# A change to a kernel

A Trainium2 kernel in Tile. Each change is traced through the code before it is run; then its result is given, and at the end why.

## The inputs

From the reference program:

~~~python
D_MODEL = 1024
BATCH = 1
SEQ = 512
DEPTH = 1
CHUNK = 64
N_PREV_CHUNKS = 8
HEAD_DIM = 64
N_HEADS_A = 8
REL_CLIP = 128
N_HEADS_B = 8
N_KV_B = 2
N_IDX_HEADS = 8
IDX_DIM = 64
TOPK_MAX = 256
Q_BLOCK = 128
ROPE_THETA = 500000.0
ROT_DIM = HEAD_DIM // 4
D_FF = 2816
EPS = 1e-6
WIDTH_A = N_HEADS_A * HEAD_DIM
WIDTH_B = N_HEADS_B * HEAD_DIM
WIDTH_KV_B = N_KV_B * HEAD_DIM
SPLIT_SIZES = (WIDTH_A, WIDTH_A, WIDTH_A,
               WIDTH_B, WIDTH_KV_B, WIDTH_KV_B,
               N_IDX_HEADS * IDX_DIM, IDX_DIM,
               N_IDX_HEADS,
               D_MODEL, D_MODEL)
D_IN = sum(SPLIT_SIZES)
N_MIXERS = 2
SB_HEADS = 16
SB_HEAD_DIM = D_MODEL // SB_HEADS
LRU_WIDTH = D_MODEL
LRU_BLOCKS = 16
LRU_BLOCK_W = LRU_WIDTH // LRU_BLOCKS
LRU_C = 8.0
CONV_W = 4
NORM_EPS = 1e-6
_drawn_inputs = setup_inputs
def setup_inputs(seed=0):
    out = dict(first_inputs(seed))
    for name, value in second_inputs(seed + 1).items():
        if name != "x":
            out[name + "_2"] = value
    return out
def setup_inputs(seed=0):
    import zlib
    import numpy as np
    out = dict(_drawn_inputs(seed))
    spreads = {}
    factors = {'n1_g': 4.362,
     'n2_g': 4.548,
     'rel_bias': 4.402,
     'n3_g': 6.512,
     'l0_ff1_norm_2': 6.249,
     'l0_mix_norm_2': 4.459,
     'l0_sb_q_norm_2': 8.0,
     'l0_sb_k_norm_2': 8.0,
     'l0_ff2_norm_2': 8.0}
    for name, (base, spread) in spreads.items():
        noise = np.random.default_rng([zlib.crc32(name.encode()), seed]).standard_normal(out[name].shape)
        drawn = base * np.exp(spread * noise) if base else spread * noise
        out[name] = __import__('jax').numpy.asarray(drawn.astype(out[name].dtype))
    for name, factor in factors.items():
        out[name] = (out[name] * factor).astype(out[name].dtype)
    return out
~~~

## The kernel

This version passes the check below.

~~~python
from contextlib import ExitStack
import numpy as np
import concourse.bass as bass
import concourse.tile as tile
from concourse import mybir
from concourse._compat import with_exitstack
F32 = mybir.dt.float32
F32R = mybir.dt.float32r
AF = mybir.ActivationFunctionType
OP = mybir.AluOpType
PSUM = bass.MemoryType.PSUM
P = 128
S = 512
D = 1024
KD = 8
DFF = 2816
NF = 22
EPS = 1e-6
NEG = -1e30
TAKEN = -3e38
T_QI, T_KI, T_QA, T_KA, T_QB, T_KB, T_GA, T_GB = 0, 4, 5, 9, 13, 17, 18, 26
N_T = 34
VCOLS = 648
VH = 324
G_N1, G_N2, G_N3, G_NF, G_F1, G_MX, G_F2 = range(7)
class Flow:
    def __init__(self):
        self.t = 0
        self.due = []
        self.dense = None
    def at(self, delay, fn):
        self.due.append((self.t + delay, fn))
    def fire(self):
        while True:
            now = [d for d in self.due if d[0] <= self.t]
            if not now:
                return
            self.due = [d for d in self.due if d[0] > self.t]
            for _, fn in now:
                fn()
    def pull(self, n):
        for _ in range(n):
            got = 0 if self.dense is None else next(self.dense, 0)
            self.t += 1
            self.fire()
            if got == 0:
                self.dense = None
            if got != 1:
                return False
        return True
    def settle(self):
        while self.due:
            self.t += 1
            self.fire()
@with_exitstack
def block_kernel(ctx: ExitStack, tc: tile.TileContext, a, out):
    nc = tc.nc
    dve, act, pe, pool = nc.vector, nc.scalar, nc.tensor, nc.gpsimd
    consts = ctx.enter_context(tc.tile_pool(name="consts", bufs=1))
    wpool = ctx.enter_context(tc.tile_pool(name="wpool", bufs=3))
    slots = ctx.enter_context(tc.tile_pool(name="slots", bufs=NSLOT))
    small = ctx.enter_context(tc.tile_pool(name="small", bufs=12))
    psum = ctx.enter_context(tc.tile_pool(name="psum", bufs=8, space=PSUM))
    if MANUAL is not None:
        ctx.enter_context(tc.manual_schedule(**MANUAL))
    def sl(dt=F32):
        return slots.tile([P, S], dt, name="sl", tag="sl")
    def bank():
        return psum.tile([P, S], F32, name="ps", tag="ps")
    plan = []
    for n in range(2 * NF):
        plan.append((a["f1_in"][n], 1024))
    def out_chunks(w):
        for m in range(KD):
            for k0, nk in ((0, 8), (8, 8), (16, 6)):
                plan.append((w[m][:, k0 * P:(k0 + nk) * P], nk * P))
    def v_chunks(w, half):
        for c0, nk in ((0, 3), (3, 3), (6, 2)):
            plan.append((w[half][:, c0 * VH:(c0 + nk) * VH], nk * VH))
    def sv_chunks(half):
        for c in range(4):
            plan.append((a["sb_v"][half][:, c * 1024:(c + 1) * 1024], 1024))
    out_chunks(a["f1_out"])
    v_chunks(a["mix_v"], 0)
    for n in MIX_HEAD:
        plan.append((a["mix_t"][n], 1024))
    v_chunks(a["mix_v"], 1)
    for n in MIX_BODY:
        plan.append((a["mix_t"][n], 1024))
    for m in range(KD):
        plan.append((a["br"][m][:, :512], 512))
    for m in range(KD):
        plan.append((a["br"][m][:, 512:], 512))
    for m in range(KD):
        plan.append((a["w_out"][m], 1024))
    for n in range(2 * NF):
        plan.append((a["f2_in"][n], 1024))
    out_chunks(a["f2_out"])
    for n in range(2 * NF):
        plan.append((a["f3_in"][n], 1024))
    out_chunks(a["f3_out"])
    for kind, n in SB_ORDER:
        if kind == "v":
            sv_chunks(n)
        else:
            plan.append((a["sb_qk"][n], 1024))
            plan.append((a["sb_qk"][8 + n], 1024))
    for m in range(KD):
        plan.append((a["sb_o"][m], 1024))
    for n in range(2 * NF):
        plan.append((a["f4_in"][n], 1024))
    out_chunks(a["f4_out"])
    raws, ready, taken = [], [], [0]
    def load_ahead(most=SPLIT_AHEAD + RAW_BUFS):
        while len(raws) < len(plan) and len(raws) < taken[0] + most:
            src, n = plan[len(raws)]
            raw = wpool.tile([P, 1024], F32, name="wraw", tag="wraw", bufs=RAW_BUFS)
            nc.sync.dma_start(raw[:, :n], src)
            raws.append(raw)
    def split_ahead(most=SPLIT_AHEAD):
        while len(ready) < len(plan) and len(ready) < taken[0] + most:
            c = len(ready)
            raw, n = raws[c], plan[c][1]
            wh = wpool.tile([P, 1024], F32R, name="wh", tag="wh", bufs=SPLIT_AHEAD + 1)
            wl = wpool.tile([P, 1024], F32R, name="wl", tag="wl", bufs=SPLIT_AHEAD + 1)
            act.activation(wh[:, :n], raw[:, :n], AF.Copy)
            dve.tensor_tensor(wl[:, :n], raw[:, :n], wh[:, :n].bitcast(F32), op=OP.subtract)
            ready.append((wh, wl))
            raws[c] = None
            load_ahead()
    def weight(src, n):
        c = taken[0]
        assert str(plan[c][0]) == str(src) and plan[c][1] == n, (c, plan[c], src)
        got = ready[c]
        ready[c] = None
        taken[0] = c + 1
        load_ahead()
        return got
    def split(x):
        h = sl(F32R)
        l = sl(F32R)
        act.activation(h, x, AF.Copy)
        dve.tensor_tensor(l, x, h.bitcast(F32), op=OP.subtract)
        return h, l
    def mm3(ps, wh, wl, xh, xl, start, stop):
        pe.matmul(ps, wh, xh, start=start, stop=False)
        pe.matmul(ps, wh, xl, start=False, stop=False)
        pe.matmul(ps, wl, xh, start=False, stop=stop)
    x = [consts.tile([P, S], F32, name=f"x{k}") for k in range(KD)]
    gains = consts.tile([P, 58], F32, name="gains")
    nc.scalar.dma_start(gains, a["gains"])
    load_ahead(1)
    for k in range(KD):
        nc.sync.dma_start(x[k], a["x"][k])
    load_ahead()
    cmat = consts.tile([P, 4 * P], F32, name="cmat")
    nc.scalar.dma_start(cmat, a["cmat"])
    ones = cmat[:, 0:P]
    ident = cmat[:, P:2 * P]
    later = cmat[:, 2 * P:3 * P]
    halves = cmat[:, 3 * P:4 * P]
    act.preload_act_table_set("natural_log_exp_and_others")
    def gain(n, k):
        return gains[:, n * 8 + k:n * 8 + k + 1]
    epst = consts.tile([P, 1], F32, name="epst")
    dve.memset(epst, EPS)
    def rsqrt(out_t, ps, scale):
        y = sl()
        act.activation(y, ps, AF.Ln, scale=scale, bias=epst)
        act.activation(y, y, AF.Exp, scale=-0.5)
        t = sl()
        dve.scalar_tensor_tensor(t, y, -0.5 * scale, y, op0=OP.mult, op1=OP.mult)
        dve.scalar_tensor_tensor(t, ps, EPS / scale, t, op0=OP.add, op1=OP.mult)
        dve.scalar_tensor_tensor(out_t, t, 1.5, y, op0=OP.add, op1=OP.mult)
    class Norm:
        def __init__(self):
            self.acc = None
        def add(self, t, scale=1.0):
            if self.acc is None:
                self.acc = sl()
                act.activation(self.acc, t, AF.Square, scale=scale)
            else:
                sq = sl()
                act.activation(sq, t, AF.Square, scale=scale)
                dve.tensor_tensor(self.acc, self.acc, sq, op=OP.add)
        def total(self):
            ps = bank()
            pe.matmul(ps, ones, self.acc, start=True, stop=True)
            return ps
        def rstd(self):
            ps = self.total()
            act.preload_act_table_set("natural_log_exp_and_others")
            r = sl()
            rsqrt(r, ps, 1.0 / D)
            return r
    def scaled_split(t, g):
        h = sl(F32R)
        l = sl(F32R)
        act.activation(h, t, AF.Copy, scale=g)
        dve.scalar_tensor_tensor(l, t, g, h.bitcast(F32), op0=OP.mult, op1=OP.subtract)
        return h, l
    def proj(ps, src, n, xs, k0=0, total=KD):
        wh, wl = weight(src, n)
        nk = n // P
        for k in range(nk):
            c = slice(k * P, (k + 1) * P)
            mm3(ps, wh[:, c], wl[:, c], xs[k0 + k][0], xs[k0 + k][1], k0 + k == 0, k0 + k == total - 1)
            if k == nk - 1:
                split_ahead()
            yield 1
    def run(g):
        for _ in g:
            pass
    def ffn(xs, rstd, w_in, w_out, done, lag=2, at=0):
        hid = []
        rs = None
        wait = []
        def finish(pg, pu):
            g = sl()
            dve.tensor_tensor(g, pg, rs, op=OP.mult)
            act.activation(g, g, AF.Silu)
            dve.tensor_tensor(g, pu, g, op=OP.mult)
            hid.append(split(g))
        for f in range(NF):
            pg, pu = bank(), bank()
            run(proj(pg, w_in[2 * f], 1024, xs))
            run(proj(pu, w_in[2 * f + 1], 1024, xs))
            wait.append((pg, pu))
            if f == at:
                rs = rstd()
            if f + 1 >= lag:
                for w in wait:
                    finish(*w)
                wait = []
        for m in range(KD):
            ps = bank()
            for k0, nk in ((0, 8), (8, 8), (16, 6)):
                run(proj(ps, w_out[m][:, k0 * P:(k0 + nk) * P], nk * P, hid, k0, NF))
            t = sl()
            dve.scalar_tensor_tensor(t, ps, 0.5, rs, op0=OP.mult, op1=OP.mult)
            dve.tensor_tensor(x[m], x[m], t, op=OP.add)
            done(m)
    norm = Norm()
    xs = []
    split_ahead(1)
    for k in range(KD):
        xs.append(scaled_split(x[k], gain(G_N1, k)))
    split_ahead()
    for k in range(KD):
        norm.add(x[k])
    later_r = consts.tile([P, P], F32R, name="later_r")
    dve.tensor_copy(later_r, later)
    ones_r = consts.tile([P, P], F32R, name="ones_r")
    dve.tensor_copy(ones_r, ones)
    cc = consts.tile([P, KD], F32, name="cc")
    dve.tensor_tensor(cc, gains[:, G_NF * 8:G_NF * 8 + 8], gains[:, G_F1 * 8:G_F1 * 8 + 8], op=OP.mult)
    qg = consts.tile([P, 1], F32, name="qg")
    dve.tensor_scalar(qg, gains[:, 56:57], 0.125, None, op0=OP.mult)
    adm = consts.tile([P, P], F32, name="adm")
    pool.memset(adm, 0.0)
    pool.memset(adm[0:64, 64:128], NEG)
    nrm2 = Norm()
    hs = []
    def done1(m):
        nrm2.add(x[m])
        hs.append(scaled_split(x[m], gain(G_N2, m)))
    ffn(xs, norm.rstd, a["f1_in"], a["f1_out"], done1, lag=3, at=1)
    F = Flow()
    cs = [sl(), sl()]
    nc.scalar.dma_start(cs[0], a["rope"][0])
    nc.scalar.dma_start(cs[1], a["rope"][1])
    turned = [sl(), sl(), sl()]
    for t in turned:
        pool.memset(t, 0.0)
    def column_of(r, out_c):
        pt = bank()
        for b in range(4):
            pe.transpose(pt[:, b * P:(b + 1) * P], r[:, b * P:(b + 1) * P], ident)
        for b in range(4):
            dve.tensor_copy(out_c[:, b:b + 1], pt[:, b * P:b * P + 1])
    rcol = consts.tile([P, 4], F32, name="rcol")
    state = {}
    T = {}
    def evac(ps, scale=1.0):
        t = sl()
        if scale == 1.0:
            dve.tensor_tensor(t, ps, state["r"], op=OP.mult)
        else:
            dve.scalar_tensor_tensor(t, ps, scale, state["r"], op0=OP.mult, op1=OP.mult)
        return t
    def rope(t, n):
        r = turned.pop(0)
        turned.append(r)
        for b in (0, 64):
            nc.scalar.dma_start(r[b:b + 8, :], t[b + 8:b + 16, :])
            nc.scalar.dma_start(r[b + 8:b + 16, :], t[b:b + 8, :])
        def finish():
            u = sl()
            dve.tensor_tensor(u, r, cs[1], op=OP.mult)
            dve.tensor_tensor(t, t, cs[0], op=OP.mult)
            dve.tensor_tensor(t, t, u, op=OP.add)
            F.at(STACK_LAG, stack)
        def stack():
            if n == T_KI:
                T[n] = split(t)
            elif n == T_KB:
                T[n] = stack_k(t, LOW), stack_k(t, HIGH)
            else:
                T[n] = stack_q(t, LOW), stack_q(t, HIGH)
        F.at(ROPE_LAG, finish)
    def t_tile(n):
        ps = bank()
        yield from proj(ps, a["mix_t"][n], 1024, hs)
        def finish():
            scale = 0.125 if n < T_KI or T_QA <= n < T_KA or T_QB <= n < T_KB else 1.0
            t = evac(ps, scale)
            if n <= T_KI or T_QB <= n <= T_KB:
                F.at(2, lambda: rope(t, n))
            elif T_QA <= n < T_QB:
                F.at(2, lambda: stack_a(t, n))
            else:
                T[n] = t
        F.at(1, finish)
    def stack_a(t, n):
        f = stack_q if n < T_KA else stack_k
        T[n] = f(t, LOW), f(t, HIGH)
    vab = [sl() for _ in range(4)]
    vb = consts.tile([P, 4, 136], F32, name="vb")
    wsc = consts.tile([P, 4, 8], F32, name="wsc")
    def v_tile(half):
        pv = [bank() for _ in range(4)]
        for c0, nk in ((0, 3), (3, 3), (6, 2)):
            wh, wl = weight(a["mix_v"][half][:, c0 * VH:(c0 + nk) * VH], nk * VH)
            for b in range(4):
                for k in range(nk):
                    kk = c0 + k
                    hh, hl = hs[kk][0][:, b * P:(b + 1) * P], hs[kk][1][:, b * P:(b + 1) * P]
                    c = slice(k * VH, (k + 1) * VH)
                    pe.matmul(pv[b][:, :VH], hh, wh[:, c], start=kk == 0, stop=False)
                    pe.matmul(pv[b][:, :VH], hh, wl[:, c], start=False, stop=False)
                    pe.matmul(pv[b][:, :VH], hl, wh[:, c], start=False, stop=kk == KD - 1)
                if b == 3:
                    split_ahead()
                yield 1
        def finish():
            for b in range(4):
                r = rcol[:, b:b + 1]
                if half == 0:
                    dve.tensor_scalar(vb[:, b, :], pv[b][:, :136], r, None, op0=OP.mult)
                    dve.tensor_scalar(vab[b][:, :VH - 136], pv[b][:, 136:VH], r, None, op0=OP.mult)
                else:
                    dve.tensor_scalar(vab[b][:, VH - 136:], pv[b][:, :VH], r, None, op0=OP.mult)
            if half == 0:
                dve.tensor_scalar(wsc, vb[:, :, 128:136], 8.0 ** -0.5, None, op0=OP.mult)
        if half == 0:
            state["r"] = nrm2.rstd()
            F.at(6, lambda: column_of(state["r"], rcol))
            F.at(7, finish)
        else:
            F.at(1, finish)
    def head_dense():
        yield from v_tile(0)
        for n in MIX_HEAD:
            yield from t_tile(n)
    ga = {}
    oa, ob = [None] * 4, [None] * 4
    def body_dense():
        yield from v_tile(1)
        for n in MIX_BODY:
            yield from t_tile(n)
        for m in range(KD):
            ps = bank()
            yield from proj(ps, a["br"][m][:, :512], 512, oa, 0, 4)
            def finish(ps=ps, m=m):
                t = sl()
                act.copy(t, ps)
                ga[m] = t
            F.at(1, finish)
    bmask = [adm, None, None, None]
    def scores():
        rl = {}
        items = [(i, h) for i in (3, 2, 1) for h in range(8)]
        def add(i, h, t):
            n = (i + 1) * P
            dve.scalar_tensor_tensor(bmask[i][:, :n], t[:, :n], wsc[:, i, h:h + 1], bmask[i][:, :n],
                                     op0=OP.mult, op1=OP.add)
        prev = None
        for i, h in items:
            n = (i + 1) * P
            if h == 0:
                bmask[i] = sl()
                pool.memset(bmask[i][:, :n], 0.0)
                pool.memset(bmask[i][0:64, n - 64:n], NEG)
            ps = bank()
            mm_pair(ps, T[T_QI + h // 2][h % 2], T[T_KI], i)
            t = sl()
            act.activation(t[:, :n], ps[:, :n], AF.Relu)
            if prev is not None:
                add(*prev)
            prev = (i, h, t)
            yield 1
        add(*prev)
        yield 1
    def topk():
        for i in (1, 2, 3):
            n = (i + 1) * P
            sc = bmask[i]
            for _ in range(16):
                m8 = small.tile([P, 8], F32, name="m8")
                dve.max(m8, sc[:, :n])
                yield 1
                dve.match_replace(sc[:, :n], m8, sc[:, :n], TAKEN)
                yield 1
            dve.tensor_scalar(sc[:, :n], sc[:, :n], 0.5 * TAKEN, NEG, op0=OP.is_gt, op1=OP.mult)
            yield 1
    def attention(items):
        live = {}
        def front(t, g):
            score, add, v_of, i, emit = items[t]
            n = (i + 1) * P
            ps = bank()
            score(ps, i, g)
            s = sl()
            mx = small.tile([P, 1], F32, name="mx")
            sm = small.tile([P, 1], F32, name="sm")
            dve.tensor_tensor_reduce(s[:, :n], ps[:, :n], add(i, g), -1.0, 3e38, OP.add, OP.min, mx)
            act.activation(s[:, :n], s[:, :n], AF.Exp, bias=mx, scale=-1.0, accum_out=sm)
            live[t, g] = (s, sm)
        def norm_(t, g):
            s, sm = live[t, g]
            n = (items[t][3] + 1) * P
            dve.reciprocal(sm, sm)
            act.activation(s[:, :n], s[:, :n], AF.Copy, scale=sm)
        def turn(t, g):
            s, _ = live[t, g]
            i = items[t][3]
            pt = bank()
            for j in range(i + 1):
                pe.transpose(pt[:, j * P:(j + 1) * P], s[:, j * P:(j + 1) * P], ident)
            st = sl()
            act.copy(st[:, :(i + 1) * P], pt[:, :(i + 1) * P])
            live[t, g] = st
        def back(ts):
            po = bank()
            for b, t in enumerate(ts):
                _, _, v_of, i, _ = items[t]
                for j in range(i + 1):
                    for g, hr in enumerate((LOW, HIGH)):
                        pe.matmul(po[hr, b * P:(b + 1) * P], v_of(j)[:, hr], live[t, g][:, j * P:(j + 1) * P],
                                  start=j == 0, stop=j == i)
            for b, t in enumerate(ts):
                items[t][4](po[:, b * P:(b + 1) * P], items[t][3])
                del live[t, 0], live[t, 1]
        nt = len(items)
        for t in range(nt + BACK + 1):
            for g in range(2):
                if t < nt:
                    front(t, g)
                if TURN <= t < nt + TURN:
                    turn(t - TURN, g)
                if g and t >= BACK and (t - BACK) % 2:
                    back((t - BACK - 1, t - BACK))
                for _ in range(TOPK_STEP):
                    next(tk, 0)
                yield 1
                if t < nt:
                    norm_(t, g)
    def emitter(store, n):
        box = {"n": 0}
        def emit(po, i):
            if not box["n"]:
                box["o"] = sl()
            act.copy(box["o"][:, i * P:(i + 1) * P], po)
            box["n"] += 1
            if box["n"] == 4:
                store[n] = split(box["o"])
        return emit
    LOW, HIGH = slice(0, 64), slice(64, 128)
    def stack_q(t, hr):
        q = sl(F32R)
        lo = HIGH if hr is LOW else LOW
        act.activation(q[hr], t[hr], AF.Copy)
        dve.tensor_tensor(q[lo], t[hr], q[hr].bitcast(F32), op=OP.subtract)
        return q
    def stack_k(t, hr):
        kh, kl = sl(F32R), sl(F32R)
        lo = HIGH if hr is LOW else LOW
        act.activation(kh[hr], t[hr], AF.Copy)
        dve.tensor_tensor(kl[hr], t[hr], kh[hr].bitcast(F32), op=OP.subtract)
        act.activation(kh[lo], t[hr], AF.Copy)
        dve.tensor_tensor(kl[lo], t[hr], kh[hr].bitcast(F32), op=OP.subtract)
        return kh, kl
    def mm_pair(ps, q, k, i):
        n = max((i + 1) * P, 256)
        for x_, part in enumerate(k):
            pe.matmul(ps[:, :n], q[:, i * P:(i + 1) * P], part[:, :n], start=x_ == 0, stop=x_ == 1)
    bias = {}
    def bias_of(h):
        bias[h] = sl()
        nc.gpsimd.dma_start(bias[h], a["bias"][h])
        pool.memset(bias[h][0:64, S - 64:S], NEG)
    items_a, items_b = [], []
    for n in range(4):
        ea, eb = emitter(oa, n), emitter(ob, n)
        def add_a(i, g, n=n):
            h = 2 * n + g
            if i == 0 and h + 2 < 8:
                bias_of(h + 2)
            return bias[h][:, S - (i + 1) * P:]
        for i in range(4):
            items_a.append((lambda ps, i, g, n=n: mm_pair(ps, T[T_QA + n][g], T[T_KA + n][g], i), add_a,
                            lambda j, n=n: vab[j][:, n * P:(n + 1) * P], i, ea))
            items_b.append((lambda ps, i, g, n=n: mm_pair(ps, T[T_QB + n][g], T[T_KB][g], i),
                            lambda i, g: bmask[i][:, :(i + 1) * P], lambda j: vb[:, j, 0:128], i, eb))
    items_b.sort(key=lambda item: item[3])
    F.dense = head_dense()
    while F.pull(1):
        pass
    F.dense = body_dense()
    bias_of(0)
    bias_of(1)
    credit = 0.0
    def weave(side, rate):
        nonlocal credit
        for _ in side:
            credit += rate
            k = int(credit)
            credit -= k
            F.pull(k)
    while T_QI + 3 not in T:
        F.pull(1)
    weave(scores(), RATE_SC)
    while T_KA not in T:
        F.pull(1)
    F.pull(2)
    tk = topk()
    weave(attention(items_a + items_b), RATE_AB)
    while F.pull(1):
        pass
    F.settle()
    mg = []
    def gates(m):
        if m < KD:
            for t in (T[T_GB + m], T[T_GA + m]):
                act.activation(t, t, AF.Sigmoid)
    gates(0)
    gates(1)
    for m in range(KD):
        pb = bank()
        run(proj(pb, a["br"][m][:, 512:], 512, ob, 0, 4))
        gates(m + 2)
        sa, sb = T.pop(T_GA + m), T.pop(T_GB + m)
        pool.tensor_tensor(sa, ga[m], sa, op=OP.mult)
        dve.tensor_tensor(sb, pb, sb, op=OP.mult)
        dve.tensor_tensor(sa, sa, sb, op=OP.add)
        mg.append(split(sa))
    norm = Norm()
    xs = []
    for m in range(KD):
        ps = bank()
        run(proj(ps, a["w_out"][m], 1024, mg))
        dve.tensor_tensor(x[m], ps, x[m], op=OP.add)
        norm.add(x[m])
        xs.append(scaled_split(x[m], gain(G_N3, m)))
    nf, nf1 = Norm(), Norm()
    ys = []
    def done2(m):
        nf.add(x[m])
        nf1.add(x[m], gain(G_NF, m))
        ys.append(scaled_split(x[m], cc[:, m:m + 1]))
    ffn(xs, norm.rstd, a["f2_in"], a["f2_out"], done2)
    def rstd_pair():
        r = nf.rstd()
        ps = nf1.total()
        m1 = sl()
        dve.tensor_tensor(m1, ps, r, op=OP.mult)
        dve.tensor_tensor(m1, m1, r, op=OP.mult)
        r2 = sl()
        rsqrt(r2, m1, 1.0 / D)
        dve.tensor_tensor(r2, r2, r, op=OP.mult)
        state["nf"] = r
        return r2
    nx = Norm()
    zs = []
    def done3(m):
        nx.add(x[m])
        zs.append(scaled_split(x[m], gain(G_MX, m)))
    def ffn3_norm():
        r2 = rstd_pair()
        for m in range(KD):
            dve.scalar_tensor_tensor(x[m], x[m], gain(G_NF, m), state["nf"], op0=OP.mult, op1=OP.mult)
        return r2
    ffn(ys, ffn3_norm, a["f3_in"], a["f3_out"], done3)
    F = Flow()
    v = [[None, None] for _ in range(4)]
    rcol2 = consts.tile([P, 4], F32, name="rcol2")
    Q, K = {}, {}
    def sv_tile(half):
        pv = [bank() for _ in range(4)]
        for c in range(4):
            wh, wl = weight(a["sb_v"][half][:, c * 1024:(c + 1) * 1024], 1024)
            for b in range(4):
                for k in range(2):
                    kk = c * 2 + k
                    hh, hl = zs[kk][0][:, b * P:(b + 1) * P], zs[kk][1][:, b * P:(b + 1) * P]
                    cl = slice(k * S, (k + 1) * S)
                    pe.matmul(pv[b], hh, wh[:, cl], start=kk == 0, stop=False)
                    pe.matmul(pv[b], hh, wl[:, cl], start=False, stop=False)
                    pe.matmul(pv[b], hl, wh[:, cl], start=False, stop=kk == KD - 1)
                    if b == 3 and k == 1:
                        split_ahead()
                    yield 1
        def finish():
            for b in range(4):
                v[b][half] = sl()
                dve.tensor_scalar(v[b][half], pv[b], rcol2[:, b:b + 1], None, op0=OP.mult)
        F.at(1, finish)
    def qk_tile(n, which, g):
        ps = bank()
        yield from proj(ps, a["sb_qk"][n], 1024, zs)
        if "r2" not in state:
            state["r2"] = nx.rstd()
            F.at(7, lambda: column_of(state["r2"], rcol2))
        def first():
            t = sl()
            dve.tensor_tensor(t, ps, state["r2"], op=OP.mult)
            sq = sl()
            act.activation(sq, t, AF.Square)
            F.at(NORM_LAG, lambda: second(t, sq))
        def second(t, sq):
            pm = bank()
            pe.matmul(pm, halves, sq, start=True, stop=True)
            rs = sl()
            rsqrt(rs, pm, 1.0 / 64)
            dve.scalar_tensor_tensor(t, t, g, rs, op0=OP.mult, op1=OP.mult)
            which[n % 8] = t
        F.at(1, first)
    def sb_dense():
        for kind, n in SB_ORDER:
            if kind == "v":
                yield from sv_tile(n)
            else:
                yield from qk_tile(n, Q, qg)
                yield from qk_tile(8 + n, K, gains[:, 57:58])
        for m in range(EARLY):
            early.append((bank(), weight(a["sb_o"][m], 1024)))
            if m == 0:
                split_ahead()
        for k in range(7):
            while os_[k] is None:
                yield 2
            for ps, (wh, wl) in early:
                c = slice(k * P, (k + 1) * P)
                mm3(ps, wh[:, c], wl[:, c], *os_[k], k == 0, False)
                yield 1
    early = []
    COLS = {0: (0, 0), 1: (1, 0), 3: (1, 384), 2: (2, 0)}
    os_ = [None] * KD
    HALF = (slice(0, 64), slice(64, 128))
    def stick():
        live = {}
        def front(n, bs):
            f = live.setdefault(n, {"lb": [{}, {}], "ls": [{}, {}], "sh": [{}, {}], "sl": [{}, {}]})
            q, k = Q[n], K[n]
            for b in bs:
                pz = [bank(), bank()]
                for sb in range(4):
                    if COLS[sb][0] != b:
                        continue
                    c, w = COLS[sb][1], S - sb * P
                    for g, hr in enumerate(HALF):
                        pe.matmul(pz[g][:, c:c + w], k[hr, sb * P:(sb + 1) * P], q[hr, sb * P:], start=True, stop=True)
                for g in range(2):
                    soft(f, g, b, pz[g])
            for b in bs:
                w = (S, 384, 256)[b]
                for g in range(2):
                    hh, ll = sl(F32R), sl(F32R)
                    ls = f["ls"][g][b]
                    act.activation(hh[:, :w], ls[:, :w], AF.Copy)
                    dve.tensor_tensor(ll[:, :w], ls[:, :w], hh[:, :w].bitcast(F32), op=OP.subtract)
                    f["sh"][g][b], f["sl"][g][b] = hh, ll
        def soft(f, g, b, pz):
            w = 256 if b == 2 else S
            l = sl()
            act.activation(l[:, :w], pz[:, :w], AF.Abs)
            act.activation(l[:, :w], l[:, :w], AF.Exp, scale=-1.0)
            act.activation(l[:, :w], l[:, :w], AF.Ln, bias=1.0)
            t = sl()
            dve.scalar_tensor_tensor(t[:, :w], pz[:, :w], 0.0, l[:, :w], op0=OP.min, op1=OP.subtract)
            dve.scalar_tensor_tensor(l[:, :w], pz[:, :w], 0.0, l[:, :w], op0=OP.max, op1=OP.add)
            diagonal(l, b)
            f["lb"][g][b], f["ls"][g][b] = t, l
        def diagonal(l, b):
            for sb in range(4):
                if COLS[sb][0] == b:
                    d = l[:, COLS[sb][1]:COLS[sb][1] + P]
                    pool.affine_select(d, d, pattern=[[1, P]], compare_op=OP.is_gt, fill=0.0,
                                       base=0, channel_multiplier=-1)
        def middle(n, g):
            f = live[n]
            sp, parts, lb = f["ls"][g], (f["sh"][g], f["sl"][g]), f["lb"][g]
            pc = [bank() for _ in range(3)]
            for sb in (0, 1, 3, 2):
                b, c = COLS[sb]
                for j in range(sb, 4):
                    bj, cj = COLS[j]
                    w = S - j * P
                    dst = pc[b][:, c + (j - sb) * P:c + (j - sb) * P + w]
                    if w == P:
                        pe.matmul(dst, later if j == sb else ones, sp[bj][:, cj:cj + w], start=j == sb, stop=True)
                        continue
                    m = later_r if j == sb else ones_r
                    for x_, part in enumerate(parts):
                        pe.matmul(dst, m, part[bj][:, cj:cj + w], start=j == sb and x_ == 0, stop=False)
            for b in range(3):
                w = 256 if b == 2 else S
                dve.tensor_tensor(lb[b][:, :w], lb[b][:, :w], pc[b][:, :w], op=OP.subtract)
                act.activation(lb[b][:, :w], lb[b][:, :w], AF.Exp)
                diagonal(lb[b], b)
        def back(n):
            lb = live.pop(n)["lb"]
            po = bank()
            for sb in range(4):
                b, c = COLS[sb]
                w = S - sb * P
                for g, hr in enumerate(HALF):
                    cv = (n % 4) * P + g * 64
                    pe.matmul(po[hr, sb * P:], v[sb][n // 4][:, cv:cv + 64], lb[g][b][:, c:c + w],
                              start=sb == 0, stop=sb == 3)
            pair = split(po)
            F.at(4, lambda: os_.__setitem__(n, pair))
        for n in range(KD + 1):
            if n < KD:
                while min(n + 1, 7) not in K and F.pull(1):
                    pass
                while n not in K:
                    F.t += 1
                    F.fire()
                front(n, (1, 2))
            yield 1
            if n:
                middle(n - 1, 0)
            yield 1
            if n < KD:
                front(n, (0,))
            yield 1
            if n:
                middle(n - 1, 1)
            yield 1
            yield 1
            if n:
                while v[0][(n - 1) // 4] is None and F.pull(1):
                    pass
                back(n - 1)
            yield 1
    F.dense = sb_dense()
    while 0 not in K:
        F.pull(1)
    credit = 0.0
    weave(stick(), RATE_SB)
    while F.pull(1):
        pass
    F.settle()
    norm = Norm()
    xs = []
    for m in range(KD):
        if m < EARLY:
            ps, (wh, wl) = early[m]
            c = slice(7 * P, 8 * P)
            mm3(ps, wh[:, c], wl[:, c], *os_[7], False, True)
            split_ahead()
        else:
            ps = bank()
            run(proj(ps, a["sb_o"][m], 1024, os_))
        dve.tensor_tensor(x[m], ps, x[m], op=OP.add)
        norm.add(x[m])
        xs.append(scaled_split(x[m], gain(G_F2, m)))
    def done4(m):
        nc.sync.dma_start(out[m], x[m])
    ffn(xs, norm.rstd, a["f4_in"], a["f4_out"], done4)
NSLOT = 66
RAW_BUFS = 2
SPLIT_AHEAD = 4
MANUAL = dict(engines={mybir.EngineType.PE, mybir.EngineType.Activation, mybir.EngineType.SP})
RATE_SC = 1.0
RATE_AB = 3.2
TOPK_STEP = 2
TURN = 2
ROPE_LAG = 10
STACK_LAG = 5
BACK = 3
RATE_SB = 3.3
NORM_LAG = 11
EARLY = 4
MIX_HEAD = [T_KI, 0, 1, 2, 3]
MIX_BODY = [T_QA, T_KA, T_QA + 1, T_KA + 1, T_QA + 2, T_KA + 2, T_QA + 3, T_KA + 3, T_QB, T_QB + 1, T_QB + 2,
            T_QB + 3, T_KB] + list(range(T_GA, T_GA + 16))
SB_ORDER = [("q", 0), ("v", 0), ("q", 1), ("q", 2), ("q", 3), ("q", 4), ("q", 5), ("v", 1), ("q", 6), ("q", 7)]
def _tiles(w, order=None):
    kk, n = w.shape
    t = w.reshape(kk // P, P, n // P, P).transpose(2, 1, 0, 3).reshape(n // P, P, kk)
    return np.ascontiguousarray(t if order is None else t[order])
def _cols(w, half):
    n = w.shape[1]
    return np.ascontiguousarray(w.reshape(KD, P, n // half, half).transpose(2, 1, 0, 3).reshape(n // half, P, KD * half))
def _rope_consts():
    inv = np.power(np.float32(500000.0), -np.arange(0, 16, 2, dtype=np.float32) / np.float32(16))
    ang = np.arange(S, dtype=np.float32)[None, :] * inv.astype(np.float32)[:, None]
    c = np.ones((P, S), np.float32)
    s = np.zeros((P, S), np.float32)
    for b in (0, 64):
        c[b:b + 16] = np.concatenate([np.cos(ang)] * 2)
        s[b:b + 16] = np.concatenate([-np.sin(ang), np.sin(ang)])
    return np.stack([c, s]).astype(np.float32)
def _const_mats():
    i = np.arange(P)
    ones = np.ones((P, P), np.float32)
    ident = np.eye(P, dtype=np.float32)
    later = (i[:, None] > i[None, :]).astype(np.float32)
    halves = (i[:, None] // 64 == i[None, :] // 64).astype(np.float32)
    return np.concatenate([ones, ident, later, halves], axis=1)
def _layout(inp):
    g = lambda n: np.asarray(inp[n])
    r = {}
    r["x"] = np.ascontiguousarray(g("x")[0].T.reshape(KD, P, S))
    cols = [g("n1_g")[0], g("n2_g")[0], g("n3_g")[0], g("nf_g"), g("l0_ff1_norm_2"), g("l0_mix_norm_2"),
            g("l0_ff2_norm_2")]
    cols = [c.reshape(KD, P).T for c in cols]
    cols += [np.concatenate([g(n)] * 2)[:, None] for n in ("l0_sb_q_norm_2", "l0_sb_k_norm_2")]
    r["gains"] = np.ascontiguousarray(np.concatenate(cols, axis=1))
    r["cmat"] = _const_mats()
    r["rope"] = _rope_consts()
    pair = np.stack([np.arange(NF), NF + np.arange(NF)], axis=1).ravel()
    for n, wi, wo in (("f1", g("ffn1_w_in")[0], g("ffn1_w_out")[0]), ("f2", g("ffn2_w_in")[0], g("ffn2_w_out")[0]),
                      ("f3", g("l0_ff1_w_in_2"), g("l0_ff1_w_out_2")), ("f4", g("l0_ff2_w_in_2"), g("l0_ff2_w_out_2"))):
        r[n + "_in"] = _tiles(wi, pair)
        r[n + "_out"] = _tiles(wo)
    w = g("w_in")[0]
    ofs = np.cumsum([0, 512, 512, 512, 512, 128, 128, 512, 64, 8, 1024, 1024])
    qa, ka, va, qb, kb, vb, qi, ki, wi, ga, gb = (np.arange(ofs[i], ofs[i + 1]) for i in range(11))
    perm = np.concatenate([np.concatenate([np.arange(h * 64, h * 64 + 64), np.arange((h + 4) * 64, (h + 5) * 64)])
                           for h in range(4)])
    r["mix_t"] = _tiles(w[:, np.concatenate([qi, ki, ki, qa, ka, qb[perm], kb, ga, gb])])
    r["mix_v"] = _cols(w[:, np.concatenate([vb, wi, va])], VH)
    q = np.arange(P)[:, None]
    c = np.arange(S)[None, :]
    r["bias"] = np.ascontiguousarray(g("rel_bias")[0][:, np.clip(384 + q - c, -128, 128) + 128])
    br = [_tiles(g("w_branch_a")[0]), _tiles(g("w_branch_b")[0][perm])]
    r["br"] = np.ascontiguousarray(np.concatenate(br, axis=2))
    r["w_out"] = _tiles(g("w_out")[0])
    wq = g("l0_sb_w_qkv_2")
    r["sb_qk"] = _tiles(wq[:, :2048])
    r["sb_v"] = _cols(wq[:, 2048:], S)
    r["sb_o"] = _tiles(g("l0_sb_w_o_2"))
    return r
def kernel(**inputs):
    import concourse.bacc as bacc
    from concourse.bass_utils import run_bass_kernel_spmd as run
    arrays = _layout(inputs)
    nc = bacc.Bacc("TRN2", target_bir_lowering=False, num_devices=1)
    aps = {n: nc.dram_tensor(f"in_{n}_dram", v.shape, mybir.dt.from_np(v.dtype), kind="ExternalInput").ap()
           for n, v in arrays.items()}
    out = nc.dram_tensor("out_0_dram", (KD, P, S), F32, kind="ExternalOutput").ap()
    with tile.TileContext(nc) as tc:
        block_kernel(tc, aps, out)
    r = run(nc, [{f"in_{n}_dram": v for n, v in arrays.items()}], core_ids=[0])
    o = r.results[0]["out_0_dram"].reshape(D, S)
    return np.ascontiguousarray(o.T).reshape(1, S, D)
~~~

## The check

Each version is built for the chip and then run in the instruction-level simulator with its race detector on. The run must end, and the outputs must be finite and agree with the reference within bounds. A version can fail by a data race, a semaphore race, a deadlock, NaN or inf, wrong values, a read of memory that it has not written, or a refusal by the build. The simulator fills memory that was never written with NaN and refuses most reads of bytes that still belong to an earlier tile. Tile gives a tile its slot at its first write; tiles of one tag take their slots in the order in which the code first writes them, while other ready work may be reordered; a deadlock over slots is found when the kernel is built. The race detector takes semaphore waits and drains, with what follows from them, as order. Queue order serves between TensorE's matmuls and transposes, except in the row-tile case below; on another engine it does not order a compute instruction's write after an earlier compute instruction's read, whatever the distance. It also counts as data races, when nothing orders them, two engines on one PSUM bank and 32-partition quadrant, reads included; two matmuls from different row tiles of one tiling mode into one bank and quadrant; and two Pool instructions in which different Q7 cores both read or both write the same 16 partitions, the cores being counted from each operand's start partition. A wait on an engine's compute instruction covers its earlier compute instructions. Most reads of SBUF or PSUM bytes last written under another tensor's name are refused, padding included.

## Change 1, to the kernel above

~~~diff
--- before.py
+++ after.py
@@ -77,9 +77,9 @@
     def v_chunks(w, half):
         for c0, nk in ((0, 3), (3, 3), (6, 2)):
             plan.append((w[half][:, c0 * VH:(c0 + nk) * VH], nk * VH))
-    def sv_chunks(half):
-        for c in range(4):
-            plan.append((a["sb_v"][half][:, c * 1024:(c + 1) * 1024], 1024))
+    def sv_chunks(quarter):
+        for c in range(2):
+            plan.append((a["sb_v"][quarter][:, c * 1024:(c + 1) * 1024], 1024))
     out_chunks(a["f1_out"])
     v_chunks(a["mix_v"], 0)
     for n in MIX_HEAD:
@@ -248,10 +248,6 @@
     split_ahead()
     for k in range(KD):
         norm.add(x[k])
-    later_r = consts.tile([P, P], F32R, name="later_r")
-    dve.tensor_copy(later_r, later)
-    ones_r = consts.tile([P, P], F32R, name="ones_r")
-    dve.tensor_copy(ones_r, ones)
     cc = consts.tile([P, KD], F32, name="cc")
     dve.tensor_tensor(cc, gains[:, G_NF * 8:G_NF * 8 + 8], gains[:, G_F1 * 8:G_F1 * 8 + 8], op=OP.mult)
     qg = consts.tile([P, 1], F32, name="qg")
@@ -592,28 +588,33 @@
         return r2
     ffn(ys, ffn3_norm, a["f3_in"], a["f3_out"], done3)
     F = Flow()
-    v = [[None, None] for _ in range(4)]
+    v = [[None] * 4 for _ in range(2)]
     rcol2 = consts.tile([P, 4], F32, name="rcol2")
     Q, K = {}, {}
-    def sv_tile(half):
-        pv = [bank() for _ in range(4)]
-        for c in range(4):
-            wh, wl = weight(a["sb_v"][half][:, c * 1024:(c + 1) * 1024], 1024)
-            for b in range(4):
-                for k in range(2):
-                    kk = c * 2 + k
+    def sv_tile(quarter):
+        pv = [bank() for _ in range(2)]
+        for c in range(2):
+            wh, wl = weight(a["sb_v"][quarter][:, c * 1024:(c + 1) * 1024], 1024)
+            for k in range(4):
+                kk = c * 4 + k
+                cl = slice(k * 256, (k + 1) * 256)
+                for b in range(4):
                     hh, hl = zs[kk][0][:, b * P:(b + 1) * P], zs[kk][1][:, b * P:(b + 1) * P]
-                    cl = slice(k * S, (k + 1) * S)
-                    pe.matmul(pv[b], hh, wh[:, cl], start=kk == 0, stop=False)
-                    pe.matmul(pv[b], hh, wl[:, cl], start=False, stop=False)
-                    pe.matmul(pv[b], hl, wh[:, cl], start=False, stop=kk == KD - 1)
-                    if b == 3 and k == 1:
+                    dst = pv[b // 2][:, (b % 2) * 256:(b % 2 + 1) * 256]
+                    pe.matmul(dst, hh, wh[:, cl], start=kk == 0 and b % 2 == 0, stop=False)
+                    pe.matmul(dst, hh, wl[:, cl], start=False, stop=False)
+                    pe.matmul(dst, hl, wh[:, cl], start=False, stop=kk == KD - 1 and b % 2 == 1)
+                    if b == 3 and k == 3:
                         split_ahead()
-                    yield 1
+                    if b % 2:
+                        yield 1
         def finish():
-            for b in range(4):
-                v[b][half] = sl()
-                dve.tensor_scalar(v[b][half], pv[b], rcol2[:, b:b + 1], None, op0=OP.mult)
+            for c in range(2):
+                t = sl()
+                for b in range(2):
+                    cl = slice(b * 256, (b + 1) * 256)
+                    dve.tensor_scalar(t[:, cl], pv[c][:, cl], rcol2[:, 2 * c + b:2 * c + b + 1], None, op0=OP.mult)
+                v[c][quarter] = t
         F.at(1, finish)
     def qk_tile(n, which, g):
         ps = bank()
@@ -633,6 +634,8 @@
             rs = sl()
             rsqrt(rs, pm, 1.0 / 64)
             dve.scalar_tensor_tensor(t, t, g, rs, op0=OP.mult, op1=OP.mult)
+            if which is K:
+                pool.tensor_copy(kz[n % 3][HALF[1], :], t[HALF[1], 2 * P:3 * P])
             which[n % 8] = t
         F.at(1, first)
     def sb_dense():
@@ -642,130 +645,148 @@
             else:
                 yield from qk_tile(n, Q, qg)
                 yield from qk_tile(8 + n, K, gains[:, 57:58])
-        for m in range(EARLY):
-            early.append((bank(), weight(a["sb_o"][m], 1024)))
-            if m == 0:
-                split_ahead()
-        for k in range(7):
-            while os_[k] is None:
-                yield 2
-            for ps, (wh, wl) in early:
-                c = slice(k * P, (k + 1) * P)
-                mm3(ps, wh[:, c], wl[:, c], *os_[k], k == 0, False)
-                yield 1
+        for ms in EARLY:
+            for m in ms:
+                early.append((bank(), weight(a["sb_o"][m], 1024)))
+            split_ahead(SPLIT_AHEAD + 1 - len(early))
+            for k in range(7):
+                while os_[k] is None:
+                    yield 2
+                for m in ms:
+                    ps, (wh, wl) = early[m]
+                    c = slice(k * P, (k + 1) * P)
+                    mm3(ps, wh[:, c], wl[:, c], *os_[k], k == 0, False)
+                    yield 1
     early = []
-    COLS = {0: (0, 0), 1: (1, 0), 3: (1, 384), 2: (2, 0)}
     os_ = [None] * KD
     HALF = (slice(0, 64), slice(64, 128))
+    kz = [consts.tile([P, P], F32, name=f"kz{i}") for i in range(3)]
+    for t in kz:
+        pool.memset(t[0:64, :], 0.0)
+    A0, A1, Z2, B1, B0 = range(5)
+    AT = ({0: (A0, 0), 1: (A1, 0), 2: (Z2, 0), 3: (A1, 384)}, {0: (B0, 0), 1: (B1, 0), 2: (Z2, 256), 3: (B1, 384)})
+    ident_n = consts.tile([P, P], F32, name="ident_n")
+    dve.tensor_scalar(ident_n, ident, NEG, None, op0=OP.mult)
+    ident_r = consts.tile([P, P], F32R, name="ident_r")
+    dve.tensor_copy(ident_r, ident)
+    hidden_r = consts.tile([P, P], F32R, name="hidden_r")
+    dve.scalar_tensor_tensor(hidden_r, later, NEG, ident_n, op0=OP.mult, op1=OP.add)
+    nlater = consts.tile([P, P], F32, name="nlater")
+    dve.scalar_tensor_tensor(nlater, later, -1.0, ident, op0=OP.mult, op1=OP.subtract)
+    nones = consts.tile([P, P], F32, name="nones")
+    dve.tensor_scalar(nones, ones, -1.0, None, op0=OP.mult)
+    nlater_r = consts.tile([P, P], F32R, name="nlater_r")
+    dve.tensor_copy(nlater_r, nlater)
+    nones_r = consts.tile([P, P], F32R, name="nones_r")
+    dve.tensor_copy(nones_r, nones)
+    HALF = (slice(0, 64), slice(64, 128))
     def stick():
-        live = {}
-        def front(n, bs):
-            f = live.setdefault(n, {"lb": [{}, {}], "ls": [{}, {}], "sh": [{}, {}], "sl": [{}, {}]})
+        def front(n):
             q, k = Q[n], K[n]
-            for b in bs:
-                pz = [bank(), bank()]
-                for sb in range(4):
-                    if COLS[sb][0] != b:
+            z = [bank() for _ in range(5)]
+            started = set()
+            for g, sb in ((0, 1), (1, 1), (0, 3), (1, 3), (0, 0), (1, 0), (0, 2)):
+                b, c = AT[g][sb]
+                pe.matmul(z[b][:, c:c + S - sb * P], k[HALF[g], sb * P:(sb + 1) * P], q[HALF[g], sb * P:],
+                          start=b not in started, stop=True, skip_group_check=True)
+                started.add(b)
+            b, c = AT[1][2]
+            pe.matmul(z[b][:, c:c + 2 * P], kz[(8 + n) % 3], q[:, 2 * P:], start=False, stop=True, skip_group_check=True)
+            for sb in (1, 3, 0, 2):
+                for g in range(2):
+                    b, c = AT[g][sb]
+                    pe.matmul(z[b][:, c:c + P], ident_r, hidden_r, start=False, stop=True, skip_group_check=True)
+            return z
+        def soft(z):
+            def one(b):
+                t = sl()
+                act.activation(t, z[b], AF.Abs)
+                act.activation(t, t, AF.Exp, scale=-1.0)
+                act.activation(t, t, AF.Ln, bias=1.0)
+                dve.scalar_tensor_tensor(t, z[b], 0.0, t, op0=OP.max, op1=OP.add)
+                return t
+            return one
+        def middle(z, sp, hl, g):
+            for j in (3, 1, 0, 2):
+                bj, cj = AT[g][j]
+                w = S - j * P
+                for sb in range(j, -1, -1):
+                    b, c = AT[g][sb]
+                    dst = z[b][:, c + (j - sb) * P:c + (j - sb) * P + w]
+                    if w == P:
+                        pe.matmul(dst, nlater if j == sb else nones, sp[bj][:, cj:cj + w], start=False, stop=True,
+                                  skip_group_check=True)
                         continue
-                    c, w = COLS[sb][1], S - sb * P
-                    for g, hr in enumerate(HALF):
-                        pe.matmul(pz[g][:, c:c + w], k[hr, sb * P:(sb + 1) * P], q[hr, sb * P:], start=True, stop=True)
-                for g in range(2):
-                    soft(f, g, b, pz[g])
-            for b in bs:
-                w = (S, 384, 256)[b]
-                for g in range(2):
-                    hh, ll = sl(F32R), sl(F32R)
-                    ls = f["ls"][g][b]
-                    act.activation(hh[:, :w], ls[:, :w], AF.Copy)
-                    dve.tensor_tensor(ll[:, :w], ls[:, :w], hh[:, :w].bitcast(F32), op=OP.subtract)
-                    f["sh"][g][b], f["sl"][g][b] = hh, ll
-        def soft(f, g, b, pz):
-            w = 256 if b == 2 else S
-            l = sl()
-            act.activation(l[:, :w], pz[:, :w], AF.Abs)
-            act.activation(l[:, :w], l[:, :w], AF.Exp, scale=-1.0)
-            act.activation(l[:, :w], l[:, :w], AF.Ln, bias=1.0)
-            t = sl()
-            dve.scalar_tensor_tensor(t[:, :w], pz[:, :w], 0.0, l[:, :w], op0=OP.min, op1=OP.subtract)
-            dve.scalar_tensor_tensor(l[:, :w], pz[:, :w], 0.0, l[:, :w], op0=OP.max, op1=OP.add)
-            diagonal(l, b)
-            f["lb"][g][b], f["ls"][g][b] = t, l
-        def diagonal(l, b):
-            for sb in range(4):
-                if COLS[sb][0] == b:
-                    d = l[:, COLS[sb][1]:COLS[sb][1] + P]
-                    pool.affine_select(d, d, pattern=[[1, P]], compare_op=OP.is_gt, fill=0.0,
-                                       base=0, channel_multiplier=-1)
-        def middle(n, g):
-            f = live[n]
-            sp, parts, lb = f["ls"][g], (f["sh"][g], f["sl"][g]), f["lb"][g]
-            pc = [bank() for _ in range(3)]
-            for sb in (0, 1, 3, 2):
-                b, c = COLS[sb]
-                for j in range(sb, 4):
-                    bj, cj = COLS[j]
-                    w = S - j * P
-                    dst = pc[b][:, c + (j - sb) * P:c + (j - sb) * P + w]
-                    if w == P:
-                        pe.matmul(dst, later if j == sb else ones, sp[bj][:, cj:cj + w], start=j == sb, stop=True)
-                        continue
-                    m = later_r if j == sb else ones_r
-                    for x_, part in enumerate(parts):
-                        pe.matmul(dst, m, part[bj][:, cj:cj + w], start=j == sb and x_ == 0, stop=False)
-            for b in range(3):
-                w = 256 if b == 2 else S
-                dve.tensor_tensor(lb[b][:, :w], lb[b][:, :w], pc[b][:, :w], op=OP.subtract)
-                act.activation(lb[b][:, :w], lb[b][:, :w], AF.Exp)
-                diagonal(lb[b], b)
-        def back(n):
-            lb = live.pop(n)["lb"]
+                    hi, lo = hl[bj]
+                    m = nlater_r if j == sb else nones_r
+                    pe.matmul(dst, m, hi[:, cj:cj + w], start=False, stop=True, skip_group_check=True)
+                    pe.matmul(dst, m, lo[:, cj:cj + w], start=False, stop=True, skip_group_check=True)
+        def weights(z, t, b):
+            act.activation(t[b], z[b], AF.Exp)
+        def back(n, t):
             po = bank()
             for sb in range(4):
-                b, c = COLS[sb]
-                w = S - sb * P
-                for g, hr in enumerate(HALF):
-                    cv = (n % 4) * P + g * 64
-                    pe.matmul(po[hr, sb * P:], v[sb][n // 4][:, cv:cv + 64], lb[g][b][:, c:c + w],
+                for g in range(2):
+                    b, c = AT[g][sb]
+                    cv = (sb % 2) * 256 + (n % 2) * P + g * 64
+                    pe.matmul(po[HALF[g], sb * P:], v[sb // 2][n // 2][:, cv:cv + 64], t[b][:, c:c + S - sb * P],
                               start=sb == 0, stop=sb == 3)
             pair = split(po)
-            F.at(4, lambda: os_.__setitem__(n, pair))
-        for n in range(KD + 1):
-            if n < KD:
-                while min(n + 1, 7) not in K and F.pull(1):
+            F.at(3, lambda: os_.__setitem__(n, pair))
+        last = None
+        for n in range(KD):
+            while n not in K and F.pull(1):
+                pass
+            while n not in K:
+                F.t += 1
+                F.fire()
+            z = front(n)
+            one = soft(z)
+            sp, hl = {}, {}
+            sp[A1] = one(A1)
+            yield 2
+            sp[A0] = one(A0)
+            yield 2
+            hl[A1] = split(sp[A1])
+            sp[Z2] = one(Z2)
+            yield 2
+            hl[A0] = split(sp[A0])
+            sp[B1] = one(B1)
+            yield 2
+            hl[Z2] = split(sp[Z2])
+            sp[B0] = one(B0)
+            yield 2
+            if n:
+                while v[1][(n - 1) // 2] is None and F.pull(1):
                     pass
-                while n not in K:
-                    F.t += 1
-                    F.fire()
-                front(n, (1, 2))
+                back(n - 1, last)
+            yield 2
+            hl[B1] = split(sp[B1])
+            yield 2
+            hl[B0] = split(sp[B0])
+            yield 2
+            middle(z, sp, hl, 0)
+            weights(z, sp, A1)
+            weights(z, sp, A0)
             yield 1
-            if n:
-                middle(n - 1, 0)
-            yield 1
-            if n < KD:
-                front(n, (0,))
-            yield 1
-            if n:
-                middle(n - 1, 1)
-            yield 1
-            yield 1
-            if n:
-                while v[0][(n - 1) // 4] is None and F.pull(1):
-                    pass
-                back(n - 1)
-            yield 1
+            middle(z, sp, hl, 1)
+            for b in (Z2, B1, B0):
+                weights(z, sp, b)
+            yield 5
+            last = sp
+        yield 7
+        back(KD - 1, last)
     F.dense = sb_dense()
-    while 0 not in K:
-        F.pull(1)
-    credit = 0.0
-    weave(stick(), RATE_SB)
+    for steps in stick():
+        F.pull(steps)
     while F.pull(1):
         pass
     F.settle()
     norm = Norm()
-    xs = []
-    for m in range(KD):
-        if m < EARLY:
+    xs = [None] * KD
+    ne = len(early)
+    for m in [ne] + list(range(ne)) + list(range(ne + 1, KD)):
+        if m < ne:
             ps, (wh, wl) = early[m]
             c = slice(7 * P, 8 * P)
             mm3(ps, wh[:, c], wl[:, c], *os_[7], False, True)
@@ -775,7 +796,7 @@
             run(proj(ps, a["sb_o"][m], 1024, os_))
         dve.tensor_tensor(x[m], ps, x[m], op=OP.add)
         norm.add(x[m])
-        xs.append(scaled_split(x[m], gain(G_F2, m)))
+        xs[m] = scaled_split(x[m], gain(G_F2, m))
     def done4(m):
         nc.sync.dma_start(out[m], x[m])
     ffn(xs, norm.rstd, a["f4_in"], a["f4_out"], done4)
@@ -790,13 +811,13 @@
 ROPE_LAG = 10
 STACK_LAG = 5
 BACK = 3
-RATE_SB = 3.3
 NORM_LAG = 11
-EARLY = 4
+EARLY = ((0, 1), (2,))
 MIX_HEAD = [T_KI, 0, 1, 2, 3]
 MIX_BODY = [T_QA, T_KA, T_QA + 1, T_KA + 1, T_QA + 2, T_KA + 2, T_QA + 3, T_KA + 3, T_QB, T_QB + 1, T_QB + 2,
             T_QB + 3, T_KB] + list(range(T_GA, T_GA + 16))
-SB_ORDER = [("q", 0), ("v", 0), ("q", 1), ("q", 2), ("q", 3), ("q", 4), ("q", 5), ("v", 1), ("q", 6), ("q", 7)]
+SB_ORDER = [("q", 0), ("v", 0), ("q", 1), ("q", 2), ("q", 3), ("v", 1), ("q", 4), ("q", 5), ("v", 2), ("q", 6),
+            ("q", 7), ("v", 3)]
 def _tiles(w, order=None):
     kk, n = w.shape
     t = w.reshape(kk // P, P, n // P, P).transpose(2, 1, 0, 3).reshape(n // P, P, kk)
@@ -851,7 +872,7 @@
     r["w_out"] = _tiles(g("w_out")[0])
     wq = g("l0_sb_w_qkv_2")
     r["sb_qk"] = _tiles(wq[:, :2048])
-    r["sb_v"] = _cols(wq[:, 2048:], S)
+    r["sb_v"] = _cols(wq[:, 2048:], 256)
     r["sb_o"] = _tiles(g("l0_sb_w_o_2"))
     return r
 def kernel(**inputs):
~~~

### Trace

1. Hunks in order.
- `sv_chunks(quarter)`: two 1024-column chunks per quarter.
- `later_r`, `ones_r` are removed from consts.
- `sv_tile`: two PSUM banks, two 256-column groups per bank, v becomes `v[2][4]`.
- `second`: a Pool copy into `kz[n % 3]`.
- `sb_dense`: `EARLY` becomes groups, held weights counted in `split_ahead`.
- New consts: three `kz` and seven 128x128 matrices.
- `stick`: five z banks per head pair, mask and cumulative sums accumulated onto the scores in PSUM.
- Tail: output order starts at `ne`, and `xs[m]` is indexed.
- `SB_ORDER` and the `_cols(..., 256)` layout.

2. Layout. `_cols(w, 256)` gives `[4, 128, 2048]`. Chunk c holds kk = 4c..4c+3, each 256 wide, matching `kk = c * 4 + k` and `cl`. The plan and `weight` use the same slices in `SB_ORDER` order, so the assert holds. Pair n takes quarter n//2, columns `(n % 2) * P + g * 64`, and token block sb sits in tile sb//2 at `(sb % 2) * 256`. `finish` fills those with `rcol2` column 2c+b. The indices agree.

3. Two groups in one `pv` bank: does the second lose data? At kk=0, b=0 has start=True, which clears the written-bits of the bank. Its next two matmuls add in columns 0-255. b=1 has start=False on columns whose bits are clear, so it overwrites, then adds. No later start touches the bank. This is the first idiom the Trainium skill's PSUM page gives for sharing a bank. The stop flag falls on the last matmul of the bank.

4. z banks. A1: (0,1) starts columns 0-383, (0,3) follows without start in 384-511. A0 and B0 are full width, and B1 mirrors A1. Z2: (0,2) starts columns 0-255, then `kz` writes 256-511 without start. Every write covers 128 partitions, so all quadrants are cleared first.
Row tiles: A1 and A0 get only rows 0-63, B1 and B0 only rows 64-127. Z2 gets a rows-0-63 matmul, then a full 128-row one. Is that a conflict? The rule concerns different row tiles of one tiling mode; the full-height matmul is another mode. The zero half of `kz` replaces the 64-127 tile that would have conflicted.

5. `kz` contents. Rows 0-63 come from the memset, rows 64-127 from K's columns 256-383, which is key block 2. `q[:, 2 * P:]` is 256 wide. K[8+n] writes `kz[(8+n) % 3]`, and front reads the same index. Can K(n+3) be traced before front(n)? Dense ends: K0 16, v0 32, K1 48, K2 64, K3 80, v1 96, K4 112, K5 128, v2 144, K6 160, K7 176, v3 192. Each K appears 12 ticks after its end: 28, 60, 76, 92, 124, 140, 172, 188. A head pair yields 22, so fronts run at 28, 60, 82, 104, 126, 148, 172, 194. K3's copy at 92 follows front0 at 28; K6 at 172 follows front3 at 104; K7 at 188 follows front4 at 126. The order holds, and Tile adds the waits. All `kz` copies start at partition 64 and the `kz` memsets touch other partitions, so among these no two cores share written rows.

6. The arithmetic. `hidden_r` is NEG where key >= query; `ident_r` transposed times it adds that to each diagonal block, a strict mask as the removed `is_gt` gave. For a masked entry Abs gives 1e30, Exp gives 0, Ln(1) gives 0, and max gives 0, so sp is 0. `nlater` is -(later + identity), so z becomes z - sp - the later sum, the old log-sigmoid minus the suffix sum. Masked entries stay near -1e30 and Exp gives 0. Everything stays finite.
Rounding: at weights that matter the partial sums are no larger than z, a few hundred at most, so the error is near 1e-4 or less.

7. `middle` trips. g=0, j=3: `sp[A1][:, 384:512]` goes to sb=3 at A1 384, sb=2 at Z2 128, sb=1 at A1 256, sb=0 at A0 384. j=1 uses A1 0:384; j=2 uses Z2 0:256. g=1 is the same, with Z2 offset 256. All five `hl` entries exist before `middle`. `weights` overwrites `sp[A1]`, `sp[A0]` after g=0, and Z2 only after g=1. Both come after the last readers.

8. PSUM count, 8 banks. z takes 5 from front until `weights`. With a v tile: 5+2, plus one transient `pm` or `po`, makes 8. At pull 97 the new projection bank makes 5+2+1, then `finish` frees two; seconds fall at ticks 4 mod 8, so none coincides. At 193, z of head 6 was last used at 189. Head 7: 5 + two early + `po` = 8 at t=204. The third early bank needs `os_[6]`, set at 207, so `po` is gone: 5+3 = 8. It fits exactly.

9. Slots of tag sl, head 6: zs 16, os_ 10 to 12 (counted as 14), v 4, sp/hl/last about 16, next Q/K with temporaries about 7, r2 1. About 58 of 66.

10. `wh`/`wl`, 5 slots. v3's end leaves sb_o 0-3 split. Two are taken, `split_ahead(3)` adds sb_o 4: five live. The third take has limit 2 and adds nothing. In the tail m=3 runs first; its `split_ahead` traces three more splits. The first takes 3's slot; the next wait for early 0 and 1, whose last matmuls need only `os_[7]` and held banks. No later ACT instruction feeds those matmuls, so there is no cycle. Extra `wraw` loads only hold SP until the splits free them.

11. `os_` waits. `yield 2` still advances one tick, and more than three pulls follow `back(6)`. The final `while F.pull(1)` meets no None for k below 7. `settle` sets `os_[7]`. v quarters at 33, 97, 145, 193 precede their backs at 70, 114, 158, 204.

12. SBUF bytes per partition: slots 135168, wpool 49152, small 1152. Old consts: x 16384, gains 256, cmat 2048, the two removed matrices 1024, adm 512, vb 2176, wsc 128, five small ones 160 = 22688. Total 208160. The change adds ten matrices and drops two: +4096, giving 212256 against about 212,800 (about 208 KiB). It fits with about 600 bytes, though the skill gives that limit only approximately.

13. Operands. Pool touches SBUF only. The F32R operands `ident_r`, `hidden_r`, `nlater_r`, `nones_r` and `hl` are each written as F32R before use. DVE inputs start in one quadrant. Bank reads by ACT and DVE are serialized by Tile against TensorE writes.

14. Weighing. No certain fault was found. The riskiest new access is the full-height `kz` matmul into Z2 after a half-height one, closed by `kz[(8 + n) % 3], q[:, 2 * P:], start=False` in full mode with rows 0-63 zeroed. The remaining doubts are the narrow SBUF margin and the group check on `pv`. The forecast is a pass.

Verdict before the run: it passes the check (chance of passing: 80 in 100).

### Result

The version passed the check. It also gave the right result on a Trainium2 chip.

## Why change 1 passed

A near version failed with a data race:

~~~text
PsumBankConflict: PSUM bank conflict (core 0): PE WRITE(ps_11256) and the earlier PE WRITE(ps_11256) both use PSUM bank 1, partitions 0-31, and nothing orders them: the earlier instruction is PE instruction #6780 and engine PE is only synchronized with PE instructions through #6776. PSUM collision: two Tensor Engine matmuls from different row tiles (stationary operands at SBUF partitions 64 and 0, tiling mode 64x128) write the same PSUM bank quadrant (partitions 0-127 and 0-127) without ordering. The PE array runs different row tiles of one tiling mode concurrently; on trn2 this is NRT error 1004 (PSUM_COLLISION) at 4 or more fp32 columns per matmul and silently wrong sums at 1-2 columns.
[cut]
~~~

From that version to this one (the hunks that bear on the fault; 2 others are left out):

~~~diff
--- before.py
+++ after.py
@@ -635,4 +635,6 @@
             rsqrt(rs, pm, 1.0 / 64)
             dve.scalar_tensor_tensor(t, t, g, rs, op0=OP.mult, op1=OP.mult)
+            if which is K:
+                pool.tensor_copy(kz[n % 3][HALF[1], :], t[HALF[1], 2 * P:3 * P])
             which[n % 8] = t
         F.at(1, first)
@@ -658,6 +660,16 @@
     early = []
     os_ = [None] * KD
+    HALF = (slice(0, 64), slice(64, 128))
+    kz = [consts.tile([P, P], F32, name=f"kz{i}") for i in range(3)]
+    for t in kz:
+        pool.memset(t[0:64, :], 0.0)
     A0, A1, Z2, B1, B0 = range(5)
     AT = ({0: (A0, 0), 1: (A1, 0), 2: (Z2, 0), 3: (A1, 384)}, {0: (B0, 0), 1: (B1, 0), 2: (Z2, 256), 3: (B1, 384)})
+    ident_n = consts.tile([P, P], F32, name="ident_n")
+    dve.tensor_scalar(ident_n, ident, NEG, None, op0=OP.mult)
+    ident_r = consts.tile([P, P], F32R, name="ident_r")
+    dve.tensor_copy(ident_r, ident)
+    hidden_r = consts.tile([P, P], F32R, name="hidden_r")
+    dve.scalar_tensor_tensor(hidden_r, later, NEG, ident_n, op0=OP.mult, op1=OP.add)
     nlater = consts.tile([P, P], F32, name="nlater")
     dve.scalar_tensor_tensor(nlater, later, -1.0, ident, op0=OP.mult, op1=OP.subtract)
@@ -674,18 +686,16 @@
             z = [bank() for _ in range(5)]
             started = set()
-            for pair in (((0, 1), (1, 1)), ((0, 3), (1, 2)), ((0, 0), (1, 0)), ((0, 2), (1, 3))):
-                for g, sb in pair:
+            for g, sb in ((0, 1), (1, 1), (0, 3), (1, 3), (0, 0), (1, 0), (0, 2)):
+                b, c = AT[g][sb]
+                pe.matmul(z[b][:, c:c + S - sb * P], k[HALF[g], sb * P:(sb + 1) * P], q[HALF[g], sb * P:],
+                          start=b not in started, stop=True, skip_group_check=True)
+                started.add(b)
+            b, c = AT[1][2]
+            pe.matmul(z[b][:, c:c + 2 * P], kz[(8 + n) % 3], q[:, 2 * P:], start=False, stop=True, skip_group_check=True)
+            for sb in (1, 3, 0, 2):
+                for g in range(2):
                     b, c = AT[g][sb]
-                    pe.matmul(z[b][:, c:c + S - sb * P], k[HALF[g], sb * P:(sb + 1) * P], q[HALF[g], sb * P:],
-                              start=b not in started, stop=True, skip_group_check=True)
-                    started.add(b)
+                    pe.matmul(z[b][:, c:c + P], ident_r, hidden_r, start=False, stop=True, skip_group_check=True)
             return z
-        def diagonal(t, b):
-            for g in range(2):
-                for sb in range(4):
-                    if AT[g][sb][0] == b:
-                        d = t[:, AT[g][sb][1]:AT[g][sb][1] + P]
-                        pool.affine_select(d, d, pattern=[[1, P]], compare_op=OP.is_gt, fill=0.0,
-                                           base=0, channel_multiplier=-1)
         def soft(z):
             def one(b):
~~~

The easiest place to break was bank Z2, the only score bank that both head halves share: AT sends (0, 2) to columns 0-255 and (1, 2) to columns 256-511. In the near version both went through `k[HALF[g], sb * P:(sb + 1) * P]`, first (1, 2) from SBUF partitions 64-127, later (0, 2) from 0-63. The message reports stationary operands "at SBUF partitions 64 and 0, tiling mode 64x128" on one PSUM bank. It names only the tile, `ps_11256`, but that tile must be a Z2 bank: only the score matmuls are half-height, and every other z bank takes them from one half only.

The rule, from the message and the skill's PSUM page: different row tiles of one tiling mode may run at once, so TensorE queue order does not separate their writes to one bank and quadrant.

Here `kz[(8 + n) % 3], q[:, 2 * P:], start=False` replaces the upper-half matmul. It spans all 128 partitions, so it is no second row tile of the 64x128 mode. `pool.memset(t[0:64, :], 0.0)` makes the other head add nothing, and the Pool copy supplies K's block 2. (0, 2) now writes first with start, so the `kz` columns find clear bits and are overwritten. The mask and cumulative-sum matmuls are full-height too. The old kernel was protected by `pz = [bank(), bank()]`, one bank per half.

The trace in hindsight. The forecast was right. Step 4 decided it: it named the row-tile conflict in Z2 and the `kz` operand that removes it; the near run confirms that hazard.

A false statement, step 4: "A1 and A0 get only rows 0-63, B1 and B0 only rows 64-127". That holds for half-height score matmuls alone; `ident_r` and the `nlater`/`nones` matmuls, all 128 rows high, also write those banks.

Recounted and right: `kz` reuse (K3 at 92 after front0 at 28, K7 at 188 after front4 at 126), eight banks at 204, five weight slots, 212256 bytes.

Step 8 missed one meeting: its "one transient `pm` or `po`" overlooks tick 92, where K3's `second` and `back(1)` both fall inside v1 while head 2 holds its five banks. That asks for nine banks; `po` comes after `pm` in the code and waits until `rsqrt` has read `pm`, so it costs a wait and no deadlock.

Step 9's "About 58 of 66" and step 6's "a few hundred at most" were estimates. The result settles the SBUF margin and the `pv` group check.

To carry over. When a change packs matmuls whose stationary operands start at different SBUF partitions into one PSUM bank and quadrant, check that no two are different row tiles of one tiling mode with nothing ordering them. If one is made full-height with a zeroed half, check that the zeros and the copied half are written before each read.
